# A change to a kernel

A Trainium2 kernel in Tile. Each change is traced through the code before it is run; then its result is given, and at the end why.

## The inputs

From the reference program:

~~~python
D_MODEL = 1024
BATCH = 1
SEQ = 256
DEPTH = 4
N_MIXERS = 3
N_RET = (DEPTH + 2) // 3
N_MOBA = (DEPTH + 1) // 3
N_DIFF = DEPTH // 3
RET_HEADS = 4
RET_DK = D_MODEL // RET_HEADS
RET_DV = 2 * RET_DK
RET_CHUNK = 128
ROPE_BASE = 10000.0
ATTN_HEADS = 16
HEAD_DIM = D_MODEL // ATTN_HEADS
MOBA_BLOCK = 256
MOBA_TOPK = 3
MOBA_Q_CHUNK = 16
DIFF_HEADS = ATTN_HEADS // 2
DIFF_V_DIM = 2 * HEAD_DIM
ATTN_Q_BLOCK = 128
REL_BUCKETS = 32
REL_MAX_EXACT = REL_BUCKETS // 2
REL_MAX_DISTANCE = 1024
D_FF = 4 * D_MODEL
EPS = 1e-6
NEG = -1e30
kernel_name = "hybrid_retention_moba_diffattn_trunk"
_drawn_inputs = setup_inputs
def setup_inputs(seed: int = 0) -> dict:
    key = jax.random.key(seed)
    ks = jax.random.split(key, 18)
    def nrm(k, shape, scale):
        return jax.random.normal(k, shape, jnp.float32) * scale
    D = D_MODEL
    ret_in = 2 * RET_HEADS * RET_DK + 2 * RET_HEADS * RET_DV
    return {
        "x": nrm(ks[0], (BATCH, SEQ, D), 1.0),
        "rel_bias": nrm(ks[1], (REL_BUCKETS, ATTN_HEADS), 0.5),
        "norm1": 1.0 + nrm(ks[2], (DEPTH, D), 0.02),
        "norm2": 1.0 + nrm(ks[3], (DEPTH, D), 0.02),
        "w_up": nrm(ks[4], (DEPTH, D, D_FF), D ** -0.5),
        "w_down": nrm(ks[5], (DEPTH, D_FF, D), D_FF ** -0.5),
        "ret_w_in": nrm(ks[6], (N_RET, D, ret_in), D ** -0.5),
        "ret_w_out": nrm(ks[7], (N_RET, RET_HEADS * RET_DV, D), (RET_HEADS * RET_DV) ** -0.5),
        "moba_w_in": nrm(ks[8], (N_MOBA, D, 3 * ATTN_HEADS * HEAD_DIM), D ** -0.5),
        "moba_q_norm": 1.0 + nrm(ks[9], (N_MOBA, HEAD_DIM), 0.02),
        "moba_k_norm": 1.0 + nrm(ks[10], (N_MOBA, HEAD_DIM), 0.02),
        "moba_w_out": nrm(ks[11], (N_MOBA, ATTN_HEADS * HEAD_DIM, D), (ATTN_HEADS * HEAD_DIM) ** -0.5),
        "diff_w_in": nrm(ks[12], (N_DIFF, D, 3 * ATTN_HEADS * HEAD_DIM), D ** -0.5),
        "diff_q_norm": 1.0 + nrm(ks[13], (N_DIFF, HEAD_DIM), 0.02),
        "diff_k_norm": 1.0 + nrm(ks[14], (N_DIFF, HEAD_DIM), 0.02),
        "diff_lambda": nrm(ks[15], (N_DIFF, 4, HEAD_DIM), 0.1),
        "diff_subln": 1.0 + nrm(ks[16], (N_DIFF, DIFF_V_DIM), 0.02),
        "diff_w_out": nrm(ks[17], (N_DIFF, DIFF_HEADS * DIFF_V_DIM, D), (DIFF_HEADS * DIFF_V_DIM) ** -0.5),
    }
def setup_inputs(seed=0):
    import zlib
    import numpy as np
    out = dict(_drawn_inputs(seed))
    spreads = {}
    factors = {'moba_q_norm': 8.0,
     'moba_k_norm': 8.0,
     'diff_q_norm': 8.0,
     'diff_k_norm': 8.0,
     'diff_subln': 8.0}
    for name, (base, spread) in spreads.items():
        noise = np.random.default_rng([zlib.crc32(name.encode()), seed]).standard_normal(out[name].shape)
        drawn = base * np.exp(spread * noise) if base else spread * noise
        out[name] = __import__('jax').numpy.asarray(drawn.astype(out[name].dtype))
    for name, factor in factors.items():
        out[name] = (out[name] * factor).astype(out[name].dtype)
    return out
~~~

## The kernel

This version passes the check below.

~~~python
import math
from contextlib import ExitStack
import numpy as np
import concourse.bass as bass
import concourse.tile as tile
from concourse import mybir
from concourse._compat import with_exitstack
F32 = mybir.dt.float32
F32R = mybir.dt.float32r
I32 = mybir.dt.int32
AF = mybir.ActivationFunctionType
OP = mybir.AluOpType
AX = mybir.AxisListType
P = 128
S = 256
D = 1024
DEPTH = 4
DFF = 4096
KC = D // P
RH, RDK, RDV = 4, 256, 512
AH, HD = 16, 64
NB_REL = 32
EPS = 1e-6
NEG = -1e30
GL = 384
ROWS = 96
@with_exitstack
def trunk(ctx, tc, x_in, rel_bias, norm1, norm2, w_up, w_down, ret_w_in, ret_w_out,
          moba_w_in, moba_q_norm, moba_k_norm, moba_w_out,
          diff_w_in, diff_q_norm, diff_k_norm, diff_lambda, diff_subln, diff_w_out,
          c_ident, c_rot, c_decay, c_bucket, c_mask, out):
    nc = tc.nc
    PE, ACT, DVE, POOL = nc.tensor, nc.scalar, nc.vector, nc.gpsimd
    PSUM = bass.MemoryType.PSUM
    const = ctx.enter_context(tc.tile_pool(name="const", bufs=1))
    wp = ctx.enter_context(tc.tile_pool(name="wp", bufs=1))
    mp = ctx.enter_context(tc.tile_pool(name="mp", bufs=1))
    pm = ctx.enter_context(tc.tile_pool(name="pm", bufs=4, space=PSUM))
    pa = ctx.enter_context(tc.tile_pool(name="pa", bufs=4, space=PSUM))
    dram = ctx.enter_context(tc.tile_pool(name="dram", bufs=1, space=bass.MemoryType.DRAM))
    ctx.enter_context(tc.manual_schedule())
    NRAW, NPC, LA = 3, 5, 4
    def mm_bank(name):
        return pm.tile([P, 512], F32, tag="mm", name=name)
    def aux_bank(name):
        return pa.tile([P, 512], F32, tag="aux", name=name)
    pending = []
    clock = [0, 0]
    def later(n, fn, *a):
        clock[1] += 1
        pending.append((clock[0] + n, clock[1], fn, a))
    def run_due():
        while True:
            due = sorted(p for p in pending if p[0] <= clock[0])
            if not due:
                return
            p = due[0]
            pending.remove(p)
            p[2](*p[3])
    def tick():
        clock[0] += 1
        run_due()
    specs = []
    def ap2(w, off, dims):
        return bass.AP(tensor=w.tensor, offset=w.offset + off, ap=dims)
    def spec_a(w, base, pitch, c0):
        specs.append((ap2(w, base + c0, [[pitch, P], [P * pitch, 8], [1, 256]]), 8, 256))
    def spec_b(w, base, pitch, c0):
        for kh in range(2):
            specs.append((ap2(w, base + kh * 512 * pitch + c0,
                              [[pitch, P], [P * pitch, 4], [1, 512]]), 4, 512))
    def spec_o(w, base, r0):
        specs.append((ap2(w, base + r0 * D, [[D, P], [P * D, 2], [1, D]]), 2, D))
    def spec_mlp(l):
        def up(s):
            spec_a(w_up, l * D * DFF, DFF, s * 256)
        def down(s):
            spec_o(w_down, l * DFF * D, s * 256)
        up(0)
        for s in range(16):
            if s + 1 < 16:
                up(s + 1)
            down(s)
    for l in range(DEPTH):
        j = l // 3
        if l % 3 == 0:
            pitch, base = 6144, j * D * 6144
            for h in range(RH):
                spec_a(ret_w_in, base, pitch, h * 256)
                spec_a(ret_w_in, base, pitch, 1024 + h * 256)
                spec_b(ret_w_in, base, pitch, 2048 + h * 512)
                spec_b(ret_w_in, base, pitch, 4096 + h * 512)
            for s in range(8):
                spec_o(ret_w_out, j * 2048 * D, s * 256)
        else:
            wi, wo = (moba_w_in, moba_w_out) if l % 3 == 1 else (diff_w_in, diff_w_out)
            for c in (0, 1024, 2048, 512, 1536, 2560):
                spec_b(wi, j * D * 3072, 3072, c)
            for s in range(4):
                spec_o(wo, j * D * D, s * 256)
        spec_mlp(l)
    raws, pieces = {}, {}
    nxt = [0, 0, 0]
    def load_raw():
        i = nxt[0]
        if i >= len(specs):
            return
        nxt[0] += 1
        src, a, b = specs[i]
        raws[i] = wp.tile([P, a, b], F32, tag="raw", name="raw", bufs=NRAW)
        nc.sync.dma_start(raws[i], src)
    def split_piece():
        i = nxt[1]
        r = i // 2
        if r >= len(specs):
            return
        nxt[1] += 1
        _, a, b = specs[r]
        half = raws[r][:, (i % 2) * (a // 2):(i % 2 + 1) * (a // 2), :]
        hi = wp.tile([P, a // 2, b], F32R, tag="hi", name="whi", bufs=NPC)
        lo = wp.tile([P, a // 2, b], F32R, tag="lo", name="wlo", bufs=NPC)
        ACT.activation(hi, half, AF.Copy)
        DVE.tensor_tensor(lo, half, hi.bitcast(F32), op=OP.subtract)
        pieces[i] = (hi, lo)
        if i % 2 == 1:
            load_raw()
    def advance():
        while nxt[1] <= nxt[2] + LA and nxt[1] // 2 < len(specs):
            split_piece()
    def take():
        p = pieces.pop(nxt[2])
        nxt[2] += 1
        return p
    ident = const.tile([P, P], F32, name="ident")
    ACT.dma_start(ident, c_ident)
    rows = mp.tile([P, P], F32, tag="pt", name="rows", bufs=6)
    DVE.memset(rows, 0.0)
    X = const.tile([P, 2, D], F32, name="X")
    xf = x_in.rearrange("b s d -> (b s) d")
    for t in range(2):
        nc.sync.dma_start(X[:, t, :], xf[t * P:(t + 1) * P, :])
    ACT.dma_start(rows[0:32, :], norm1.rearrange("l (c p) -> (l c) p", p=P))
    ACT.dma_start(rows[32:64, :], norm2.rearrange("l (c p) -> (l c) p", p=P))
    for i, w in enumerate((moba_q_norm, moba_k_norm, diff_q_norm, diff_k_norm)):
        for g in range(2):
            POOL.dma_start(rows[64 + i:65 + i, g * HD:(g + 1) * HD], w)
    POOL.dma_start(rows[68:69, :], diff_subln)
    for _ in range(NRAW):
        load_raw()
    rot = const.tile([P, 2, S], F32, name="rot")
    ACT.dma_start(rot, c_rot.rearrange("a p s -> p a s"))
    decay = const.tile([P, RH, S], F32, name="decay")
    ACT.dma_start(decay, c_decay.rearrange("h p s -> p h s"))
    rb = const.tile([NB_REL, AH], F32, name="rb")
    POOL.dma_start(rb, rel_bias)
    cos_b = rot[:, 0:1, :].to_broadcast([P, 2, S])
    sin_b = rot[:, 1:2, :].to_broadcast([P, 2, S])
    W = const.tile([P, P], F32, name="W")
    wps = aux_bank("wps")
    PE.transpose(wps[:, :P], rows, ident)
    DVE.tensor_copy(W, wps[:, :P])
    qsc = const.tile([P, 4], F32, name="qsc")
    lam_init = 0.8 - 0.6 * math.exp(-0.3 * 2)
    DVE.tensor_scalar(qsc[:, 0:1], W[:, 64:65], HD ** -0.5, None, op0=OP.mult)
    DVE.tensor_scalar(qsc[:, 1:2], W[:, 66:67], HD ** -0.5, None, op0=OP.mult)
    DVE.tensor_scalar(qsc[:, 2:3], W[:, 68:69], 1.0 - lam_init, None, op0=OP.mult)
    def wn(l, which, k):
        c = 32 * which + l * KC + k
        return W[:, c:c + 1]
    def small(name, shape):
        return mp.tile(shape, F32, tag="sm_" + name, name=name, bufs=3)
    def rsqrt(y, v, name):
        t = small(name + "_t", list(v.shape))
        DVE.tensor_scalar(y.bitcast(I32), v.bitcast(I32), -0.5, 1597463007.0, op0=OP.mult, op1=OP.add)
        for _ in range(3):
            DVE.tensor_tensor(t, y, y, op=OP.mult)
            DVE.scalar_tensor_tensor(t, t, -0.5, v, op0=OP.mult, op1=OP.mult)
            DVE.scalar_tensor_tensor(y, t, 1.5, y, op0=OP.add, op1=OP.mult)
    junk = const.tile([P, D], mybir.dt.bfloat16, name="junk")
    st = {}
    def norm_new():
        st["hi"] = mp.tile([P, KC, S], F32R, tag="xhi", name="xhi")
        st["lo"] = mp.tile([P, KC, S], F32R, tag="xlo", name="xlo")
    def norm_quarter(l, which, c, t):
        ps = aux_bank("xt")
        for i in range(4):
            k = c * 4 + i
            PE.transpose(ps[:, i * P:(i + 1) * P], X[:, t, k * P:(k + 1) * P], ident)
        for i in range(4):
            k = c * 4 + i
            hi = st["hi"][:, k, t * P:(t + 1) * P]
            src = ps[:, i * P:(i + 1) * P]
            ACT.activation(hi, src, AF.Copy, scale=wn(l, which, k))
            DVE.scalar_tensor_tensor(st["lo"][:, k, t * P:(t + 1) * P], src, wn(l, which, k),
                                     hi.bitcast(F32), op0=OP.mult, op1=OP.subtract)
    def rms(which):
        ss = small("ss", [P, 2])
        for t in range(2):
            ACT.activation(junk, X[:, t, :], AF.Square, accum_out=ss[:, t:t + 1])
        me = small("me", [P, 2])
        DVE.tensor_scalar(me, ss, 1.0 / D, EPS, op0=OP.mult, op1=OP.add)
        st["me"] = me
        r2 = small("r2", [P, 2])
        DVE.reciprocal(r2, me)
        st["r2"] = r2
        if which == 0:
            r = small("r", [P, 2])
            rsqrt(r, me, "r")
            st["r"] = r
    def passes(ps, ah, al, bh, bl, first, last):
        PE.matmul(ps, lhsT=ah, rhs=bh, start=first, stop=False, skip_group_check=True)
        PE.matmul(ps, lhsT=ah, rhs=bl, start=False, stop=False, skip_group_check=True)
        PE.matmul(ps, lhsT=al, rhs=bh, start=False, stop=last, skip_group_check=True)
    def mm_a(ps, half, first_of_phase=False):
        advance()
        hi, lo = take()
        for m in range(2):
            for kk in range(4):
                k = half * 4 + kk
                passes(ps[:, m * S:(m + 1) * S], hi[:, kk, m * P:(m + 1) * P], lo[:, kk, m * P:(m + 1) * P],
                       st["hi"][:, k, :], st["lo"][:, k, :],
                       half == 0 and m == 0 and kk == 0, half == 1 and m == 1 and kk == 3)
            if first_of_phase and m == 0:
                tick()
        tick()
    def mm_b(pst, q):
        advance()
        hi, lo = take()
        for kk in range(2):
            k = q * 2 + kk
            for t in range(2):
                tt = slice(t * P, (t + 1) * P)
                passes(pst[t], st["hi"][:, k, tt], st["lo"][:, k, tt], hi[:, kk, :], lo[:, kk, :],
                       q == 0 and kk == 0, q == 3 and kk == 1)
    QUARTERS = ((0, 0), (0, 1), (1, 0), (1, 1))
    def acc_new():
        st["acc"] = {q: mm_bank("acc") for q in QUARTERS}
    def mm_o(q, piece, src, first, last):
        c, t = q
        hi, lo = piece
        uh, ul = src
        tt = slice(t * P, (t + 1) * P)
        cc = slice(c * 512, (c + 1) * 512)
        passes(st["acc"][q], uh[:, tt], ul[:, tt], hi[:, 0, cc], lo[:, 0, cc], first, last)
    def out_piece(src, first):
        advance()
        pc = take()
        for q in QUARTERS:
            mm_o(q, pc, src, first, False)
        tick()
    def finish(srcs, r2, nxt_norm):
        advance()
        pcs = [take() for _ in srcs]
        if nxt_norm is not None:
            norm_new()
        for q in QUARTERS:
            for i, (pc, src) in enumerate(zip(pcs, srcs)):
                mm_o(q, pc, src, False, i == len(srcs) - 1)
            c, t = q
            xs = X[:, t, c * 512:(c + 1) * 512]
            ps = st["acc"][q]
            if r2 is None:
                DVE.tensor_tensor(xs, ps, xs, op=OP.add)
            else:
                DVE.scalar_tensor_tensor(xs, ps, r2[:, t:t + 1], xs, op0=OP.mult, op1=OP.add)
            if nxt_norm is None:
                nc.sync.dma_start(out.rearrange("b s d -> (b s) d")[t * P:(t + 1) * P, c * 512:(c + 1) * 512], xs)
            else:
                later(1, norm_quarter, nxt_norm[0], nxt_norm[1], c, t)
            if q != QUARTERS[-1]:
                tick()
        if nxt_norm is not None:
            later(4, rms, nxt_norm[1])
    def mlp(l):
        U = {}
        def act_u(s, ps):
            u = mp.tile([P, 512], F32, tag="t2k", name="u", bufs=4)
            ACT.activation(u, ps, AF.Relu)
            DVE.scalar_tensor_tensor(u, ps, 0.0, u, op0=OP.max, op1=OP.mult)
            uh = mp.tile([P, 2, S], F32R, tag="uh", name="uh", bufs=2)
            ul = mp.tile([P, 2, S], F32R, tag="ul", name="ul", bufs=2)
            uf = u.rearrange("p (m s) -> p m s", m=2)
            ACT.activation(uh, uf, AF.Copy)
            DVE.tensor_tensor(ul, uf, uh.bitcast(F32), op=OP.subtract)
            U[s] = [(uh[:, m, :], ul[:, m, :]) for m in range(2)]
        def up(s):
            ps = aux_bank("up")
            mm_a(ps, 0, s == 0)
            mm_a(ps, 1)
            act_u(s, ps)
        up(0)
        acc = False
        for s in range(16):
            if s + 1 < 16:
                up(s + 1)
            if not acc:
                acc_new()
                acc = True
            if s < 15:
                for m in range(2):
                    out_piece(U[s][m], s == 0 and m == 0)
                del U[s]
            else:
                finish(U[s], st["r2"], (l + 1, 0) if l + 1 < DEPTH else None)
    def retention(l):
        OT = {}
        def rotary(ps, dst):
            v = ps.rearrange("p (m s) -> p m s", m=2)
            a = mp.tile([P, 2, S], F32, tag="t2k", name="ra", bufs=4)
            b = mp.tile([P, 2, S], F32, tag="t2k", name="rb_", bufs=4)
            DVE.tensor_tensor(a, v, cos_b, op=OP.mult)
            DVE.tensor_tensor(b, v, sin_b, op=OP.mult)
            DVE.tensor_tensor(dst[:, 0, :], a[:, 0, :], b[:, 1, :], op=OP.subtract)
            DVE.tensor_tensor(dst[:, 1, :], b[:, 0, :], a[:, 1, :], op=OP.add)
        def scores(h, e):
            ps = aux_bank("s")
            qk = e["qk"]
            for jt, (o, n) in enumerate(((0, S), (P, P))):
                c0 = jt * S
                for c in range(2):
                    PE.matmul(ps[:, c0:c0 + n], lhsT=qk[:, 2 + c, jt * P:(jt + 1) * P],
                              rhs=qk[:, c, o:S], start=c == 0, stop=c == 1)
            s = mp.tile([P, GL], F32, tag="pt", name="s", bufs=6)
            for jt, n in ((0, S), (1, P)):
                c0 = jt * S
                DVE.scalar_tensor_tensor(s[:, c0:c0 + n], ps[:, c0:c0 + n], st["r2"][:, jt:jt + 1],
                                         decay[:, h, :n], op0=OP.mult, op1=OP.mult)
            e["s"] = s
        def av(h, e):
            s, v = e["s"], e["v"]
            o = [aux_bank("o") for _ in range(2)]
            PE.matmul(o[0], lhsT=s[:, 0:P], rhs=v[:, 0, :], start=True, stop=True)
            PE.matmul(o[1], lhsT=s[:, P:S], rhs=v[:, 0, :], start=True, stop=False)
            PE.matmul(o[1], lhsT=s[:, S:GL], rhs=v[:, 1, :], start=False, stop=True)
            so = small("so", [P, 2])
            for t in range(2):
                ACT.activation(junk[:, :512], o[t], AF.Square, accum_out=so[:, t:t + 1])
            m = small("om", [P, 2])
            DVE.tensor_tensor(m, so, st["r2"], op=OP.mult)
            DVE.tensor_scalar(m, m, 1.0 / RDV, EPS, op0=OP.mult, op1=OP.add)
            f = small("of", [P, 2])
            rsqrt(f, m, "of")
            DVE.tensor_tensor(f, f, st["r"], op=OP.mult)
            e["o"], e["f"] = o, f
        def gate(h, e, pst):
            g = mp.tile([P, 2, 512], F32, tag="p4k", name="g", bufs=6)
            for t in range(2):
                r = st["r"][:, t:t + 1]
                ACT.activation(g[:, t, :], pst[t], AF.Sigmoid, scale=r)
                DVE.scalar_tensor_tensor(g[:, t, :], pst[t], r, g[:, t, :], op0=OP.mult, op1=OP.mult)
            e["g"] = g
        def gated(h, e, t):
            go = mp.tile([P, 512], F32, tag="t2k", name="go", bufs=4)
            DVE.scalar_tensor_tensor(go, e["o"][t], e["f"][:, t:t + 1], e["g"][:, t, :],
                                     op0=OP.mult, op1=OP.mult)
            e["go", t] = go
        def to_feat(h, e, t):
            if h not in OT:
                OT[h] = (mp.tile([P, 4, S], F32R, tag="ot%d" % h, name="oh"),
                         mp.tile([P, 4, S], F32R, tag="ol%d" % h, name="ol"))
            ps = aux_bank("oT")
            for i in range(4):
                PE.transpose(ps[:, i * P:(i + 1) * P], e["go", t][:, i * P:(i + 1) * P], ident)
            v = ps.rearrange("p (i s) -> p i s", i=4)
            hi = OT[h][0][:, :, t * P:(t + 1) * P]
            lo = OT[h][1][:, :, t * P:(t + 1) * P]
            ACT.activation(hi, v, AF.Copy)
            DVE.tensor_tensor(lo, v, hi.bitcast(F32), op=OP.subtract)
        for h in range(RH):
            e = {}
            qk = mp.tile([P, 4, S], F32, tag="p4k", name="qk", bufs=6)
            e["qk"] = qk
            for w in range(2):
                ps = aux_bank("qk")
                mm_a(ps, 0, h == 0 and w == 0)
                mm_a(ps, 1)
                rotary(ps, qk[:, 2 * w:2 * w + 2, :])
            later(2, scores, h, e)
            for w in range(2):
                pst = [mm_bank("vg") for _ in range(2)]
                for q in range(4):
                    mm_b(pst, q)
                    tick()
                if w == 0:
                    v = mp.tile([P, 2, 512], F32, tag="p4k", name="v", bufs=6)
                    for t in range(2):
                        ACT.activation(v[:, t, :], pst[t], AF.Copy)
                    e["v"] = v
                    later(1, av, h, e)
                else:
                    gate(h, e, pst)
                    for t in range(2):
                        gated(h, e, t)
                        later(2, to_feat, h, e, t)
        acc_new()
        for c in range(14):
            h, i = divmod(c, 4)
            out_piece((OT[h][0][:, i, :], OT[h][1][:, i, :]), c == 0)
        finish([(OT[3][0][:, i, :], OT[3][1][:, i, :]) for i in (2, 3)], None, (l, 1))
    BT = {}
    def build_bias():
        g = dram.tile([AH, GL], F32, name="gd")
        bk = mp.tile([NB_REL, GL], F32, tag="pt", name="bk", bufs=6)
        POOL.dma_start(bk, c_bucket)
        msk = mp.tile([AH, GL], F32, tag="pt", name="msk", bufs=6)
        POOL.dma_start(msk, bass.AP(tensor=c_mask.tensor, offset=c_mask.offset, ap=[[0, AH], [1, GL]]))
        ps = aux_bank("gps")
        PE.matmul(ps[:AH, :GL], lhsT=rb, rhs=bk, start=True, stop=True)
        gs = mp.tile([AH, GL], F32, tag="pt", name="gs", bufs=6)
        DVE.tensor_tensor(gs, ps[:AH, :GL], msk, op=OP.add)
        POOL.dma_start(g, gs)
        for b in range(4):
            BT[b] = mp.tile([P, 4, S], F32, tag="ot%d" % b if b < 2 else "ol%d" % (b - 2), name="bt")
            POOL.dma_start(BT[b], bass.AP(tensor=g.tensor, offset=g.offset + b * 4 * GL,
                                          ap=[[1, P], [GL, 4], [1, S]]))
    def lambda_full():
        lam = mp.tile([P, 4, HD], F32, tag="pt", name="lam", bufs=6)
        POOL.dma_start(lam, bass.AP(tensor=diff_lambda.tensor, offset=diff_lambda.offset,
                                    ap=[[0, P], [HD, 4], [1, HD]]))
        d = small("ld", [P, 2])
        for i in range(2):
            DVE.scalar_tensor_tensor(junk[:, :HD], lam[:, 2 * i, :], 1.0, lam[:, 2 * i + 1, :],
                                     op0=OP.mult, op1=OP.mult, accum_out=d[:, i:i + 1])
        ACT.activation(d, d, AF.Exp)
        nl = const.tile([P, 1], F32, name="nl")
        DVE.tensor_tensor(nl, d[:, 1:2], d[:, 0:1], op=OP.subtract)
        DVE.tensor_scalar(nl, nl, -lam_init, None, op0=OP.add)
        st["nl"] = nl
    def attention(l):
        diff = l % 3 == 2
        if not BT:
            build_bias()
        QT = [mp.tile([P, 4, S], F32, tag="p4k", name="qT", bufs=6) for _ in range(2)]
        KZ = [mp.tile([P, 4, 2, S], F32, tag="kz%d" % b, name="kz") for b in range(2)]
        for b in range(2):
            POOL.memset(KZ[b][0:HD, :, 1, :], 0.0)
            POOL.memset(KZ[b][HD:P, :, 0, :], 0.0)
        V = [mp.tile([P, D], F32, tag="p4k", name="vt", bufs=6) for _ in range(2)]
        OT = [(mp.tile([P, 4, S], F32R, tag="ot%d" % (2 + b), name="oh"),
               mp.tile([P, 4, S], F32R, tag="ol%d" % (2 + b), name="ol")) for b in range(2)]
        if diff:
            lambda_full()
        qs = qsc[:, 1:2] if diff else qsc[:, 0:1]
        ks = W[:, 67:68] if diff else W[:, 65:66]
        PT, SM = {}, {}
        def qk_norm(b, isk, pst):
            ss = small("qss", [P, 2, 8])
            m = small("qm", [P, 2, 8])
            em = small("qem", [P, 2])
            DVE.tensor_scalar(em, st["me"], EPS, None, op0=OP.mult)
            for t in range(2):
                sq = mp.tile([P, 512], F32, tag="t2k", name="sq", bufs=4)
                ACT.activation(sq, pst[t], AF.Square)
                DVE.tensor_reduce(ss[:, t, :], sq.rearrange("p (h d) -> p h d", d=HD), axis=AX.X, op=OP.add)
            for t in range(2):
                DVE.tensor_scalar(m[:, t, :], ss[:, t, :], 1.0 / HD, em[:, t:t + 1], op0=OP.mult, op1=OP.add)
            f = small("qf", [P, 2, 8])
            rsqrt(f, m, "qf")
            qn = []
            for t in range(2):
                o = mp.tile([P, 512], F32, tag="t2k", name="qn", bufs=4)
                DVE.tensor_tensor(o.rearrange("p (h d) -> p h d", d=HD),
                                  pst[t].rearrange("p (h d) -> p h d", d=HD),
                                  f[:, t, :].unsqueeze(2).to_broadcast([P, 8, HD]), op=OP.mult)
                qn.append(o)
            later(2, qk_t, b, isk, qn)
        def qk_t(b, isk, qn):
            for t in range(2):
                ps = aux_bank("qkT")
                for i in range(4):
                    PE.transpose(ps[:, i * P:(i + 1) * P], qn[t][:, i * P:(i + 1) * P], ident)
                v = ps.rearrange("p (i s) -> p i s", i=4)
                tt = slice(t * P, (t + 1) * P)
                if isk:
                    ACT.activation(KZ[b][0:HD, :, 0, tt], v[0:HD], AF.Copy, scale=ks[0:HD])
                    DVE.tensor_scalar(KZ[b][HD:P, :, 1, tt], v[HD:P], ks[HD:P], None, op0=OP.mult)
                else:
                    ACT.activation(QT[b][:, :, tt], v, AF.Copy, scale=qs)
            if isk:
                for i in range(4):
                    later(1 + i, softmax, b, i)
        def softmax(b, i):
            p = b * 4 + i
            nm = small("nm", [P, 2, 2])
            sm = mp.tile([P, 2, 2], F32, tag="smx", name="sm", bufs=12)
            E = []
            for qt in range(2):
                n = (qt + 1) * P
                ps = aux_bank("sc").rearrange("p (h k) -> p h k", h=2)
                PE.matmul(ps[:, :, :n], lhsT=QT[b][:, i, qt * P:(qt + 1) * P], rhs=KZ[b][:, i, :, :n],
                          start=True, stop=True)
                e = mp.tile([P, 2, n], F32, tag="e%d" % qt, name="e", bufs=3)
                E.append(e)
                for hh in range(2):
                    h = 2 * p + hh
                    DVE.tensor_tensor_reduce(e[:, hh, :], ps[:, hh, :n], BT[h // 4][:, h % 4, n - 1::-1],
                                             -1.0, 3e38, OP.add, OP.min, accum_out=nm[:, qt, hh:hh + 1])
                    ACT.activation(e[:, hh, :], e[:, hh, :], AF.Exp, bias=nm[:, qt, hh:hh + 1], scale=-1.0,
                                   accum_out=sm[:, qt, hh:hh + 1])
            SM[p] = sm
            later(1, probs, p, E, sm)
        def probs(p, E, sm):
            rs = small("rs", [P, 2, 2])
            DVE.reciprocal(rs, sm)
            if diff:
                c = small("dc", [P, 2])
                DVE.scalar_tensor_tensor(c, sm[:, :, 0], st["nl"], rs[:, :, 1], op0=OP.mult, op1=OP.mult)
                for qt in range(2):
                    DVE.scalar_tensor_tensor(E[qt][:, 0, :], E[qt][:, 1, :], c[:, qt:qt + 1], E[qt][:, 0, :],
                                             op0=OP.mult, op1=OP.add)
            else:
                for qt in range(2):
                    for hh in range(2):
                        DVE.tensor_scalar(E[qt][:, hh, :], E[qt][:, hh, :], rs[:, qt, hh:hh + 1], None, op0=OP.mult)
            later(1, probs_t, p, E)
        def probs_t(p, E):
            PT[p] = []
            for hh in range(1 if diff else 2):
                ps = aux_bank("pT")
                PE.transpose(ps[:, 0:P], E[0][:, hh, :], ident)
                PE.transpose(ps[:, P:S], E[1][:, hh, 0:P], ident)
                PE.transpose(ps[:, S:GL], E[1][:, hh, P:S], ident)
                s = mp.tile([P, GL], F32, tag="pt", name="pT", bufs=6)
                if hh == 0:
                    ACT.activation(s, ps[:, :GL], AF.Copy)
                else:
                    DVE.tensor_copy(s, ps[:, :GL])
                PT[p].append(s)
            ready(p)
        avq = []
        vdone = set()
        def ready(p):
            avq.append(p)
            pump()
        def pump():
            while avq and avq[0] // 4 in vdone:
                p = avq.pop(0)
                later(1, av_diff if diff else av_moba, p)
        def av_moba(p):
            ps = aux_bank("oT")
            for kt in range(2):
                for hh in range(2):
                    c0 = (2 * p + hh) * HD
                    PE.matmul(ps[hh * HD:(hh + 1) * HD, kt * P:S], lhsT=V[kt][:, c0:c0 + HD],
                              rhs=PT[p][hh][:, kt * S:kt * P + S], start=kt == 0, stop=kt == 1,
                              skip_group_check=True)
            b, i = divmod(p, 4)
            hi, lo = OT[b][0][:, i, :], OT[b][1][:, i, :]
            ACT.activation(hi, ps[:, :S], AF.Copy)
            DVE.tensor_tensor(lo, ps[:, :S], hi.bitcast(F32), op=OP.subtract)
        def av_diff(p):
            ps = aux_bank("od")
            s = PT[p][0]
            vs = slice(p * P, (p + 1) * P)
            PE.matmul(ps[:, 0:P], lhsT=s[:, 0:P], rhs=V[0][:, vs], start=True, stop=True)
            PE.matmul(ps[:, P:S], lhsT=s[:, P:S], rhs=V[0][:, vs], start=True, stop=False)
            PE.matmul(ps[:, P:S], lhsT=s[:, S:GL], rhs=V[1][:, vs], start=False, stop=True)
            so = small("so", [P, 2])
            for qt in range(2):
                ACT.activation(junk[:, :P], ps[:, qt * P:(qt + 1) * P], AF.Square, accum_out=so[:, qt:qt + 1])
            s1 = SM[p][:, :, 0]
            m = small("om", [P, 2])
            DVE.scalar_tensor_tensor(m, s1, EPS, s1, op0=OP.mult, op1=OP.mult)
            DVE.scalar_tensor_tensor(m, so, 1.0 / P, m, op0=OP.mult, op1=OP.add)
            f = small("of", [P, 2])
            rsqrt(f, m, "of")
            on = mp.tile([P, 2, P], F32, tag="on", name="on", bufs=2)
            for qt in range(2):
                DVE.tensor_scalar(on[:, qt, :], ps[:, qt * P:(qt + 1) * P], f[:, qt:qt + 1], None, op0=OP.mult)
            later(1, od_t, p, on)
        def od_t(p, on):
            ps = aux_bank("oT")
            for qt in range(2):
                PE.transpose(ps[:, qt * P:(qt + 1) * P], on[:, qt, :], ident)
            b, i = divmod(p, 4)
            hi, lo = OT[b][0][:, i, :], OT[b][1][:, i, :]
            ACT.activation(hi, ps[:, :S], AF.Copy, scale=qsc[:, 2:3])
            DVE.scalar_tensor_tensor(lo, ps[:, :S], qsc[:, 2:3], hi.bitcast(F32), op0=OP.mult, op1=OP.subtract)
        for idx, (kind, b) in enumerate(((0, 0), (1, 0), (2, 0), (0, 1), (1, 1), (2, 1))):
            pst = [mm_bank("qkv") for _ in range(2)]
            for q in range(4):
                mm_b(pst, q)
                if q < 3:
                    tick()
            if kind < 2:
                qk_norm(b, kind, pst)
            else:
                for t in range(2):
                    ACT.activation(V[t][:, b * 512:(b + 1) * 512], pst[t], AF.Copy, scale=st["r"][:, t:t + 1])
                vdone.add(b)
                pump()
            tick()
        acc_new()
        srcs = [(OT[c // 4][0][:, c % 4, :], OT[c // 4][1][:, c % 4, :]) for c in range(8)]
        for c in range(6):
            out_piece(srcs[c], c == 0)
        finish(srcs[6:], None, (l, 1))
    norm_new()
    for c in range(2):
        for t in range(2):
            norm_quarter(0, 0, c, t)
    later(3, rms, 0)
    for l in range(DEPTH):
        if l % 3 == 0:
            retention(l)
        else:
            attention(l)
        mlp(l)
    assert not pending and not pieces, (pending, pieces)
_INS = ["x", "rel_bias", "norm1", "norm2", "w_up", "w_down", "ret_w_in", "ret_w_out",
        "moba_w_in", "moba_q_norm", "moba_k_norm", "moba_w_out",
        "diff_w_in", "diff_q_norm", "diff_k_norm", "diff_lambda", "diff_subln", "diff_w_out"]
def _consts():
    f = np.float32
    ident = np.eye(P, dtype=f)
    inv = f(10000.0) ** (-np.arange(0, RDK, 2, dtype=f) / f(RDK))
    ang = (np.arange(S, dtype=f)[None, :] * inv[:, None]).astype(f)
    rot = np.stack([np.cos(ang), np.sin(ang)]).astype(f)
    rel = np.arange(S)[None, :] - np.arange(P)[:, None]
    lg = np.log(f(1.0) - f(2.0) ** (f(-5.0) - np.arange(RH, dtype=f))).astype(np.float64)
    decay = np.where(rel[None] >= 0, np.exp(np.maximum(rel, 0)[None] * lg[:, None, None]), 0.0) * RDK ** -0.5
    dist = np.arange(GL) - 127
    n = np.maximum(dist, 0)
    nf = np.maximum(n, 1).astype(f)
    large = 16 + (np.log(nf / f(16)) / f(math.log(64.0)) * f(16)).astype(np.int32)
    bkt = np.where(n < 16, n, np.minimum(large, NB_REL - 1))
    onehot = ((np.arange(NB_REL)[:, None] == bkt[None]) & (dist >= 0)[None]).astype(f)
    mask = np.where(dist >= 0, 0.0, NEG).astype(f)[None]
    return {"c_ident": ident, "c_rot": rot, "c_decay": decay.astype(f), "c_bucket": onehot, "c_mask": mask}
def kernel(**inputs):
    import concourse.bacc as _bacc
    from concourse.bass_utils import run_bass_kernel_spmd as _run
    nc = _bacc.Bacc("TRN2", target_bir_lowering=False, num_devices=1)
    arrays, args = {}, []
    given = [(n, inputs[n]) for n in _INS] + list(_consts().items())
    for name, a in given:
        a = np.ascontiguousarray(a)
        arrays[f"in_{name}_dram"] = a
        args.append(nc.dram_tensor(f"in_{name}_dram", a.shape, mybir.dt.from_np(a.dtype), kind="ExternalInput").ap())
    args.append(nc.dram_tensor("out_0_dram", (1, S, D), F32, kind="ExternalOutput").ap())
    with tile.TileContext(nc) as tc:
        trunk(tc, *args)
    r = _run(nc, [arrays], core_ids=[0])
    return r.results[0]["out_0_dram"]
~~~

## The check

Each version is built for the chip and then run in the instruction-level simulator with its race detector on. The run must end, and the outputs must be finite and agree with the reference within bounds. A version can fail by a data race, a semaphore race, a deadlock, NaN or inf, wrong values, a read of memory that it has not written, or a refusal by the build. The simulator fills memory that was never written with NaN and refuses most reads of bytes that still belong to an earlier tile. Tile gives a tile its slot at its first write; tiles of one tag take their slots in the order in which the code first writes them, while other ready work may be reordered; a deadlock over slots is found when the kernel is built.

## Change 1, to the kernel above

~~~diff
--- before.py
+++ after.py
@@ -28,7 +28,7 @@
 def trunk(ctx, tc, x_in, rel_bias, norm1, norm2, w_up, w_down, ret_w_in, ret_w_out,
           moba_w_in, moba_q_norm, moba_k_norm, moba_w_out,
           diff_w_in, diff_q_norm, diff_k_norm, diff_lambda, diff_subln, diff_w_out,
-          c_ident, c_rot, c_decay, c_bucket, c_mask, out):
+          c_ident, c_rd, c_bucket, c_mask, out):
     nc = tc.nc
     PE, ACT, DVE, POOL = nc.tensor, nc.scalar, nc.vector, nc.gpsimd
     PSUM = bass.MemoryType.PSUM
@@ -39,7 +39,7 @@
     pa = ctx.enter_context(tc.tile_pool(name="pa", bufs=4, space=PSUM))
     dram = ctx.enter_context(tc.tile_pool(name="dram", bufs=1, space=bass.MemoryType.DRAM))
     ctx.enter_context(tc.manual_schedule())
-    NRAW, NPC, LA = 3, 5, 4
+    NRAW, NPC, LA = 3, 6, 5
     def mm_bank(name):
         return pm.tile([P, 512], F32, tag="mm", name=name)
     def aux_bank(name):
@@ -94,7 +94,7 @@
                 spec_o(ret_w_out, j * 2048 * D, s * 256)
         else:
             wi, wo = (moba_w_in, moba_w_out) if l % 3 == 1 else (diff_w_in, diff_w_out)
-            for c in (0, 1024, 2048, 512, 1536, 2560):
+            for c in (0, 1024, 512, 1536, 2048, 2560):
                 spec_b(wi, j * D * 3072, 3072, c)
             for s in range(4):
                 spec_o(wo, j * D * D, s * 256)
@@ -132,38 +132,40 @@
         nxt[2] += 1
         return p
     ident = const.tile([P, P], F32, name="ident")
-    ACT.dma_start(ident, c_ident)
-    rows = mp.tile([P, P], F32, tag="pt", name="rows", bufs=6)
-    DVE.memset(rows, 0.0)
+    rows = mp.tile([HD, P], F32, tag="t2k", name="rows", bufs=4)
     X = const.tile([P, 2, D], F32, name="X")
     xf = x_in.rearrange("b s d -> (b s) d")
+    ACT.dma_start(ident, c_ident)
+    nc.sync.dma_start(X[:, 0, 0:512], xf[0:P, 0:512])
+    ACT.dma_start(rows[0:32, :], norm1.rearrange("l (c p) -> (l c) p", p=P))
+    nc.sync.dma_start(X[:, 1, 0:512], xf[P:S, 0:512])
+    ACT.dma_start(rows[32:64, :], norm2.rearrange("l (c p) -> (l c) p", p=P))
+    load_raw()
     for t in range(2):
-        nc.sync.dma_start(X[:, t, :], xf[t * P:(t + 1) * P, :])
-    ACT.dma_start(rows[0:32, :], norm1.rearrange("l (c p) -> (l c) p", p=P))
-    ACT.dma_start(rows[32:64, :], norm2.rearrange("l (c p) -> (l c) p", p=P))
+        nc.sync.dma_start(X[:, t, 512:D], xf[t * P:(t + 1) * P, 512:D])
+    for _ in range(1, NRAW):
+        load_raw()
+    rb = const.tile([NB_REL, AH], F32, name="rb")
+    POOL.dma_start(rb, rel_bias)
+    rows2 = mp.tile([8, P], F32, tag="t2k", name="rows2", bufs=4)
+    POOL.memset(rows2, 0.0)
     for i, w in enumerate((moba_q_norm, moba_k_norm, diff_q_norm, diff_k_norm)):
         for g in range(2):
-            POOL.dma_start(rows[64 + i:65 + i, g * HD:(g + 1) * HD], w)
-    POOL.dma_start(rows[68:69, :], diff_subln)
-    for _ in range(NRAW):
-        load_raw()
-    rot = const.tile([P, 2, S], F32, name="rot")
-    ACT.dma_start(rot, c_rot.rearrange("a p s -> p a s"))
-    decay = const.tile([P, RH, S], F32, name="decay")
-    ACT.dma_start(decay, c_decay.rearrange("h p s -> p h s"))
-    rb = const.tile([NB_REL, AH], F32, name="rb")
-    POOL.dma_start(rb, rel_bias)
-    cos_b = rot[:, 0:1, :].to_broadcast([P, 2, S])
-    sin_b = rot[:, 1:2, :].to_broadcast([P, 2, S])
-    W = const.tile([P, P], F32, name="W")
+            POOL.dma_start(rows2[i:i + 1, g * HD:(g + 1) * HD], w)
+    POOL.dma_start(rows2[4:5, :], diff_subln)
+    W = const.tile([P, HD + 8], F32, name="W")
     wps = aux_bank("wps")
-    PE.transpose(wps[:, :P], rows, ident)
-    DVE.tensor_copy(W, wps[:, :P])
+    PE.transpose(wps[:, :HD], rows, ident[:HD, :HD])
+    DVE.tensor_copy(W[:, :HD], wps[:, :HD])
     qsc = const.tile([P, 4], F32, name="qsc")
     lam_init = 0.8 - 0.6 * math.exp(-0.3 * 2)
-    DVE.tensor_scalar(qsc[:, 0:1], W[:, 64:65], HD ** -0.5, None, op0=OP.mult)
-    DVE.tensor_scalar(qsc[:, 1:2], W[:, 66:67], HD ** -0.5, None, op0=OP.mult)
-    DVE.tensor_scalar(qsc[:, 2:3], W[:, 68:69], 1.0 - lam_init, None, op0=OP.mult)
+    def head_weights():
+        wps2 = aux_bank("wps2")
+        PE.transpose(wps2[:, :8], rows2, ident[:8, :8])
+        DVE.tensor_copy(W[:, HD:HD + 8], wps2[:, :8])
+        DVE.tensor_scalar(qsc[:, 0:1], W[:, 64:65], HD ** -0.5, None, op0=OP.mult)
+        DVE.tensor_scalar(qsc[:, 1:2], W[:, 66:67], HD ** -0.5, None, op0=OP.mult)
+        DVE.tensor_scalar(qsc[:, 2:3], W[:, 68:69], 1.0 - lam_init, None, op0=OP.mult)
     def wn(l, which, k):
         c = 32 * which + l * KC + k
         return W[:, c:c + 1]
@@ -182,17 +184,19 @@
         st["hi"] = mp.tile([P, KC, S], F32R, tag="xhi", name="xhi")
         st["lo"] = mp.tile([P, KC, S], F32R, tag="xlo", name="xlo")
     def norm_quarter(l, which, c, t):
-        ps = aux_bank("xt")
-        for i in range(4):
-            k = c * 4 + i
-            PE.transpose(ps[:, i * P:(i + 1) * P], X[:, t, k * P:(k + 1) * P], ident)
-        for i in range(4):
-            k = c * 4 + i
-            hi = st["hi"][:, k, t * P:(t + 1) * P]
-            src = ps[:, i * P:(i + 1) * P]
-            ACT.activation(hi, src, AF.Copy, scale=wn(l, which, k))
-            DVE.scalar_tensor_tensor(st["lo"][:, k, t * P:(t + 1) * P], src, wn(l, which, k),
-                                     hi.bitcast(F32), op0=OP.mult, op1=OP.subtract)
+        tt = slice(t * P, (t + 1) * P)
+        for pair in range(2):
+            ps = aux_bank("xt")
+            for i in range(2):
+                k = c * 4 + pair * 2 + i
+                PE.transpose(ps[:, i * P:(i + 1) * P], X[:, t, k * P:(k + 1) * P], ident)
+            for i in range(2):
+                k = c * 4 + pair * 2 + i
+                ACT.activation(st["hi"][:, k, tt], ps[:, i * P:(i + 1) * P], AF.Copy, scale=wn(l, which, k))
+            for i in range(2):
+                k = c * 4 + pair * 2 + i
+                DVE.scalar_tensor_tensor(st["lo"][:, k, tt], ps[:, i * P:(i + 1) * P], wn(l, which, k),
+                                         st["hi"][:, k, tt].bitcast(F32), op0=OP.mult, op1=OP.subtract)
     def rms(which):
         ss = small("ss", [P, 2])
         for t in range(2):
@@ -220,10 +224,10 @@
                 passes(ps[:, m * S:(m + 1) * S], hi[:, kk, m * P:(m + 1) * P], lo[:, kk, m * P:(m + 1) * P],
                        st["hi"][:, k, :], st["lo"][:, k, :],
                        half == 0 and m == 0 and kk == 0, half == 1 and m == 1 and kk == 3)
-            if first_of_phase and m == 0:
-                tick()
+                if first_of_phase and m == 0 and kk == 1:
+                    tick()
         tick()
-    def mm_b(pst, q):
+    def mm_b(pst, q, first_of_phase=False):
         advance()
         hi, lo = take()
         for kk in range(2):
@@ -232,6 +236,8 @@
                 tt = slice(t * P, (t + 1) * P)
                 passes(pst[t], st["hi"][:, k, tt], st["lo"][:, k, tt], hi[:, kk, :], lo[:, kk, :],
                        q == 0 and kk == 0, q == 3 and kk == 1)
+            if first_of_phase and kk == 0:
+                tick()
     QUARTERS = ((0, 0), (0, 1), (1, 0), (1, 1))
     def acc_new():
         st["acc"] = {q: mm_bank("acc") for q in QUARTERS}
@@ -249,7 +255,6 @@
             mm_o(q, pc, src, first, False)
         tick()
     def finish(srcs, r2, nxt_norm):
-        advance()
         pcs = [take() for _ in srcs]
         if nxt_norm is not None:
             norm_new()
@@ -277,8 +282,8 @@
             u = mp.tile([P, 512], F32, tag="t2k", name="u", bufs=4)
             ACT.activation(u, ps, AF.Relu)
             DVE.scalar_tensor_tensor(u, ps, 0.0, u, op0=OP.max, op1=OP.mult)
-            uh = mp.tile([P, 2, S], F32R, tag="uh", name="uh", bufs=2)
-            ul = mp.tile([P, 2, S], F32R, tag="ul", name="ul", bufs=2)
+            uu = mp.tile([P, 4, S], F32R, tag="p4k", name="uu", bufs=6)
+            uh, ul = uu[:, 0:2, :], uu[:, 2:4, :]
             uf = u.rearrange("p (m s) -> p m s", m=2)
             ACT.activation(uh, uf, AF.Copy)
             DVE.tensor_tensor(ul, uf, uh.bitcast(F32), op=OP.subtract)
@@ -296,14 +301,20 @@
             if not acc:
                 acc_new()
                 acc = True
-            if s < 15:
+            if s < 14:
                 for m in range(2):
                     out_piece(U[s][m], s == 0 and m == 0)
                 del U[s]
+            elif s == 14:
+                out_piece(U[s][0], False)
             else:
-                finish(U[s], st["r2"], (l + 1, 0) if l + 1 < DEPTH else None)
+                finish([U[14][1]] + U[15], st["r2"], (l + 1, 0) if l + 1 < DEPTH else None)
     def retention(l):
         OT = {}
+        kd = mp.tile([P, 8, S], F32, tag="kd", name="kd")
+        ACT.dma_start(kd[:, 0:6, :], c_rd.rearrange("a p s -> p a s"))
+        cos_b = kd[:, 0:1, :].to_broadcast([P, 2, S])
+        sin_b = kd[:, 1:2, :].to_broadcast([P, 2, S])
         def rotary(ps, dst):
             v = ps.rearrange("p (m s) -> p m s", m=2)
             a = mp.tile([P, 2, S], F32, tag="t2k", name="ra", bufs=4)
@@ -320,11 +331,11 @@
                 for c in range(2):
                     PE.matmul(ps[:, c0:c0 + n], lhsT=qk[:, 2 + c, jt * P:(jt + 1) * P],
                               rhs=qk[:, c, o:S], start=c == 0, stop=c == 1)
-            s = mp.tile([P, GL], F32, tag="pt", name="s", bufs=6)
+            s = mp.tile([P, GL], F32, tag="pe", name="s", bufs=9)
             for jt, n in ((0, S), (1, P)):
                 c0 = jt * S
                 DVE.scalar_tensor_tensor(s[:, c0:c0 + n], ps[:, c0:c0 + n], st["r2"][:, jt:jt + 1],
-                                         decay[:, h, :n], op0=OP.mult, op1=OP.mult)
+                                         kd[:, 2 + h, :n], op0=OP.mult, op1=OP.mult)
             e["s"] = s
         def av(h, e):
             s, v = e["s"], e["v"]
@@ -393,20 +404,20 @@
                         gated(h, e, t)
                         later(2, to_feat, h, e, t)
         acc_new()
-        for c in range(14):
+        for c in range(13):
             h, i = divmod(c, 4)
             out_piece((OT[h][0][:, i, :], OT[h][1][:, i, :]), c == 0)
-        finish([(OT[3][0][:, i, :], OT[3][1][:, i, :]) for i in (2, 3)], None, (l, 1))
+        finish([(OT[3][0][:, i, :], OT[3][1][:, i, :]) for i in (1, 2, 3)], None, (l, 1))
     BT = {}
     def build_bias():
         g = dram.tile([AH, GL], F32, name="gd")
-        bk = mp.tile([NB_REL, GL], F32, tag="pt", name="bk", bufs=6)
+        bk = mp.tile([NB_REL, GL], F32, tag="pe", name="bk", bufs=9)
         POOL.dma_start(bk, c_bucket)
-        msk = mp.tile([AH, GL], F32, tag="pt", name="msk", bufs=6)
+        msk = mp.tile([AH, GL], F32, tag="pe", name="msk", bufs=9)
         POOL.dma_start(msk, bass.AP(tensor=c_mask.tensor, offset=c_mask.offset, ap=[[0, AH], [1, GL]]))
         ps = aux_bank("gps")
         PE.matmul(ps[:AH, :GL], lhsT=rb, rhs=bk, start=True, stop=True)
-        gs = mp.tile([AH, GL], F32, tag="pt", name="gs", bufs=6)
+        gs = mp.tile([AH, GL], F32, tag="pe", name="gs", bufs=9)
         DVE.tensor_tensor(gs, ps[:AH, :GL], msk, op=OP.add)
         POOL.dma_start(g, gs)
         for b in range(4):
@@ -414,7 +425,7 @@
             POOL.dma_start(BT[b], bass.AP(tensor=g.tensor, offset=g.offset + b * 4 * GL,
                                           ap=[[1, P], [GL, 4], [1, S]]))
     def lambda_full():
-        lam = mp.tile([P, 4, HD], F32, tag="pt", name="lam", bufs=6)
+        lam = mp.tile([P, 4, HD], F32, tag="pe", name="lam", bufs=9)
         POOL.dma_start(lam, bass.AP(tensor=diff_lambda.tensor, offset=diff_lambda.offset,
                                     ap=[[0, P], [HD, 4], [1, HD]]))
         d = small("ld", [P, 2])
@@ -431,10 +442,15 @@
         if not BT:
             build_bias()
         QT = [mp.tile([P, 4, S], F32, tag="p4k", name="qT", bufs=6) for _ in range(2)]
-        KZ = [mp.tile([P, 4, 2, S], F32, tag="kz%d" % b, name="kz") for b in range(2)]
-        for b in range(2):
-            POOL.memset(KZ[b][0:HD, :, 1, :], 0.0)
-            POOL.memset(KZ[b][HD:P, :, 0, :], 0.0)
+        KZ = {}
+        if "kz" not in st:
+            st["kz"] = mp.tile([P, 4, 2, S], F32, tag="kd", name="kz")
+            POOL.memset(st["kz"][0:HD, :, 1, :], 0.0)
+            POOL.memset(st["kz"][HD:P, :, 0, :], 0.0)
+        KZ[0] = KZ[1] = st["kz"]
+        t0 = clock[0]
+        def at(tk, fn, *a):
+            later(max(t0 + tk - clock[0], 0), fn, *a)
         V = [mp.tile([P, D], F32, tag="p4k", name="vt", bufs=6) for _ in range(2)]
         OT = [(mp.tile([P, 4, S], F32R, tag="ot%d" % (2 + b), name="oh"),
                mp.tile([P, 4, S], F32R, tag="ol%d" % (2 + b), name="ol")) for b in range(2)]
@@ -443,6 +459,7 @@
         qs = qsc[:, 1:2] if diff else qsc[:, 0:1]
         ks = W[:, 67:68] if diff else W[:, 65:66]
         PT, SM = {}, {}
+        SM0, AV0 = (13, 20), (20, 24)
         def qk_norm(b, isk, pst):
             ss = small("qss", [P, 2, 8])
             m = small("qm", [P, 2, 8])
@@ -463,7 +480,7 @@
                                   pst[t].rearrange("p (h d) -> p h d", d=HD),
                                   f[:, t, :].unsqueeze(2).to_broadcast([P, 8, HD]), op=OP.mult)
                 qn.append(o)
-            later(2, qk_t, b, isk, qn)
+            later(3, qk_t, b, isk, qn)
         def qk_t(b, isk, qn):
             for t in range(2):
                 ps = aux_bank("qkT")
@@ -478,19 +495,19 @@
                     ACT.activation(QT[b][:, :, tt], v, AF.Copy, scale=qs)
             if isk:
                 for i in range(4):
-                    later(1 + i, softmax, b, i)
+                    at(SM0[b] + i, softmax, b, i)
         def softmax(b, i):
             p = b * 4 + i
             nm = small("nm", [P, 2, 2])
             sm = mp.tile([P, 2, 2], F32, tag="smx", name="sm", bufs=12)
-            E = []
+            ee = mp.tile([P, 2 * GL], F32, tag="pe", name="e", bufs=9)
+            E = [ee[:, 0:S].rearrange("p (h k) -> p h k", h=2), ee[:, S:].rearrange("p (h k) -> p h k", h=2)]
             for qt in range(2):
                 n = (qt + 1) * P
                 ps = aux_bank("sc").rearrange("p (h k) -> p h k", h=2)
                 PE.matmul(ps[:, :, :n], lhsT=QT[b][:, i, qt * P:(qt + 1) * P], rhs=KZ[b][:, i, :, :n],
                           start=True, stop=True)
-                e = mp.tile([P, 2, n], F32, tag="e%d" % qt, name="e", bufs=3)
-                E.append(e)
+                e = E[qt]
                 for hh in range(2):
                     h = 2 * p + hh
                     DVE.tensor_tensor_reduce(e[:, hh, :], ps[:, hh, :n], BT[h // 4][:, h % 4, n - 1::-1],
@@ -515,27 +532,19 @@
             later(1, probs_t, p, E)
         def probs_t(p, E):
             PT[p] = []
+            pp = mp.tile([P, 2, GL], F32, tag="pe", name="pT", bufs=9)
             for hh in range(1 if diff else 2):
                 ps = aux_bank("pT")
                 PE.transpose(ps[:, 0:P], E[0][:, hh, :], ident)
                 PE.transpose(ps[:, P:S], E[1][:, hh, 0:P], ident)
                 PE.transpose(ps[:, S:GL], E[1][:, hh, P:S], ident)
-                s = mp.tile([P, GL], F32, tag="pt", name="pT", bufs=6)
+                s = pp[:, hh, :]
                 if hh == 0:
                     ACT.activation(s, ps[:, :GL], AF.Copy)
                 else:
                     DVE.tensor_copy(s, ps[:, :GL])
                 PT[p].append(s)
-            ready(p)
-        avq = []
-        vdone = set()
-        def ready(p):
-            avq.append(p)
-            pump()
-        def pump():
-            while avq and avq[0] // 4 in vdone:
-                p = avq.pop(0)
-                later(1, av_diff if diff else av_moba, p)
+            at(AV0[p // 4] + p % 4, av_diff if diff else av_moba, p)
         def av_moba(p):
             ps = aux_bank("oT")
             for kt in range(2):
@@ -567,7 +576,7 @@
             on = mp.tile([P, 2, P], F32, tag="on", name="on", bufs=2)
             for qt in range(2):
                 DVE.tensor_scalar(on[:, qt, :], ps[:, qt * P:(qt + 1) * P], f[:, qt:qt + 1], None, op0=OP.mult)
-            later(1, od_t, p, on)
+            later(2, od_t, p, on)
         def od_t(p, on):
             ps = aux_bank("oT")
             for qt in range(2):
@@ -576,10 +585,10 @@
             hi, lo = OT[b][0][:, i, :], OT[b][1][:, i, :]
             ACT.activation(hi, ps[:, :S], AF.Copy, scale=qsc[:, 2:3])
             DVE.scalar_tensor_tensor(lo, ps[:, :S], qsc[:, 2:3], hi.bitcast(F32), op0=OP.mult, op1=OP.subtract)
-        for idx, (kind, b) in enumerate(((0, 0), (1, 0), (2, 0), (0, 1), (1, 1), (2, 1))):
+        for idx, (kind, b) in enumerate(((0, 0), (1, 0), (0, 1), (1, 1), (2, 0), (2, 1))):
             pst = [mm_bank("qkv") for _ in range(2)]
             for q in range(4):
-                mm_b(pst, q)
+                mm_b(pst, q, idx == 0 and q == 0)
                 if q < 3:
                     tick()
             if kind < 2:
@@ -587,19 +596,18 @@
             else:
                 for t in range(2):
                     ACT.activation(V[t][:, b * 512:(b + 1) * 512], pst[t], AF.Copy, scale=st["r"][:, t:t + 1])
-                vdone.add(b)
-                pump()
             tick()
         acc_new()
         srcs = [(OT[c // 4][0][:, c % 4, :], OT[c // 4][1][:, c % 4, :]) for c in range(8)]
-        for c in range(6):
+        for c in range(5):
             out_piece(srcs[c], c == 0)
-        finish(srcs[6:], None, (l, 1))
+        finish(srcs[5:], None, (l, 1))
     norm_new()
     for c in range(2):
         for t in range(2):
             norm_quarter(0, 0, c, t)
     later(3, rms, 0)
+    later(10, head_weights)
     for l in range(DEPTH):
         if l % 3 == 0:
             retention(l)
@@ -626,7 +634,7 @@
     bkt = np.where(n < 16, n, np.minimum(large, NB_REL - 1))
     onehot = ((np.arange(NB_REL)[:, None] == bkt[None]) & (dist >= 0)[None]).astype(f)
     mask = np.where(dist >= 0, 0.0, NEG).astype(f)[None]
-    return {"c_ident": ident, "c_rot": rot, "c_decay": decay.astype(f), "c_bucket": onehot, "c_mask": mask}
+    return {"c_ident": ident, "c_rd": np.concatenate([rot, decay.astype(f)]), "c_bucket": onehot, "c_mask": mask}
 def kernel(**inputs):
     import concourse.bacc as _bacc
     from concourse.bass_utils import run_bass_kernel_spmd as _run
~~~

### Trace

1. Hunks in order.
- Signature: `c_rot`, `c_decay` become `c_rd`.
- `NPC, LA` become 6, 5 (tags `hi`, `lo`).
- Weight order: both V blocks move last.
- Start: `rows` becomes [64,128] in `t2k`; `rows2` [8,128] is new in `t2k`; X loads in column halves; `W` becomes [128,72]; `head_weights` is deferred.
- `norm_quarter`: two aux banks of two transposes each.
- `mm_a` ticks after kk 1; `mm_b` gains an optional extra tick.
- `finish` drops `advance()`; callers pass three sources.
- `uh`, `ul` become views of `uu` (`p4k`).
- Retention: tile `kd` holds rot and decay.
- Tags `pt`, `e0`, `e1` become `pe`, 9 slots.
- Attention: one `kz` in tag `kd`, clock-based `at`, `SM0, AV0 = (13, 20), (20, 24)`, queue `avq`/`vdone`/`pump` removed, loop reordered.
- `_consts`: the concatenation.

2. Piece supply. `while nxt[1] <= nxt[2] + LA` leaves six pieces ready, the current one included. The last `out_piece` takes one, so five remain. `finish` takes three without `advance()`, so `pieces.pop` finds them: in the MLP at s=15, `[U[14][1]] + U[15]`; in retention c=13,14,15; in attention 5,6,7. Six live pieces equal NPC=6. The next `advance()` splits again only after these takes. Closed.

3. Space. Per partition: `rot` and `decay` free 6 KiB; two `kz` of 8 KiB become one `kd` of 8 KiB; `uh` and `ul` free 8; `hi`/`lo` gain 8; `pt` plus `e` of 18 KiB become 27. The net is a fall, even before the smaller `W`. Closed.

4. Start-up. `rows[0:32]` and `rows[32:64]` are both loaded, so the 64-row transpose reads only written bytes. `rows2` is zeroed by `POOL.memset` before its DMAs; rows 5 to 7 are therefore zero. Transposes use `ident[:8, :8]` and `ident[:HD, :HD]`, matching contraction sizes. `W` column 64 onward is written by `head_weights` at clock 10, during layer 0, and outside `head_weights` is read first in layer 1. Does `rows2`, held until clock 10, block `t2k`? At h=0, `ra`, `rb_` take two slots beside `rows` and `rows2`; at w=1 the slots of `rows`, `ra`, `rb_` have been released, so two are free without `rows2`. Closed, allocation being from free slots.

5. `kd`: `c_rd` is [6,128,256] and fills `kd[:, 0:6, :]`. `cos_b` is plane 0, `sin_b` plane 1, decay planes 2 to 5, read as `kd[:, 2 + h, :n]`. Planes 6 and 7 are never read. Closed.

6. `norm_quarter` reads `ps[:, i*P:...]` with i in 0,1, both just transposed into. The scale columns of `wn` lie below 64. Legal; PSUM is read as a single tensor input by VectorE, with the other input in SBUF. Closed.

7. The attention clock, relative to `t0 = clock[0]`, taken before any tick of the phase. `mm_b(pst, q, idx == 0 and q == 0)` runs `if first_of_phase and kk == 0: tick()` once.
- idx 0 (Q0): extra tick 1, q0 →2, q1 →3, q2 →4; `qk_norm` at 4; closing tick 5.
- idx 1 (K0): 6, 7, 8; `qk_norm` at 8; 9.
- idx 2 (Q1): 10, 11, 12; norm at 12; 13.
- idx 3 (K1): 14, 15, 16; norm at 16; 17.
- idx 4 (V0): q0 →18, q1 →19, q2 →20; q3; evacuation at 20; 21.
- idx 5 (V1): 22, 23, 24; evacuation at 24; 25.

8. Shared `kz`. `later(3, qk_t, ...)` places the K0 transposes at 11 and K1 at 19. `softmax(0, i)` runs at 13..16 and `softmax(1, i)` at 20..23. So all block 0 reads of `kz` are traced before the K1 writes at 19, and all block 1 reads after. Q1 arrives at 15. The zero halves are never overwritten: K writes hit `[0:HD, :, 0]` and `[HD:P, :, 1]` only. Closed; reuse in layer 2 also holds, and layer 3 replaces it with a new `kd`.

9. `pe` liveness: per head pair an `ee` lives about two ticks after its softmax, and a `pp` until its AV. `pp` of pairs 0..3 appear at 15..18 and are consumed at 20..23, while `ee` of the next block begins at 20. At most about four `pp` plus three `ee` with a new one fit nine. Closed.

10. AV against V. The old code gated this with `while avq and avq[0] // 4 in vdone`. The new code relies on `at(AV0[p // 4] + p % 4, ...)`. For p=0: `softmax` at 13, `probs` at 14, `probs_t` at 15, which calls `at(20, av_moba, 0)`, entering `pending` with due time t0+20. Is V block 0 written before clock 20's due work runs?

11. Clock 20 is reached by the tick after q2 of idx 4 (step 7). That tick calls `run_due()`, whose test is `p[0] <= clock[0]`, so `av_moba(0)` runs there. The V evacuation, `ACT.activation(V[t][:, b * 512:(b + 1) * 512], pst[t], AF.Copy, ...)`, stands after the whole q loop, past q3. So `lhsT=V[kt][:, c0:c0 + HD]` with c0=0 and 64 is read before any write of the new tiles `V[0]` and `V[1]`. They do not even have a slot at that point, since their first write comes later.

12. Check on the count: dropping the extra tick would put the V0 evacuation at 19 and the closing tick at 20, making 20 and 24 exact. The extra tick is real, because idx 0 passes `True` for q=0 and kk==0 is visited once. Nothing else adjusts t0: `at` computes `t0 + tk - clock[0]`, so the due time is absolute.

13. Other pairs. p=1..3 run at 21..23, after the V0 evacuation, in order. p=4 would be due at 24: `softmax(1,0)` at 20, `probs_t` at 22, then the tick after q2 of idx 5 reaches 24 before V1 columns 512:1024 are evacuated. So p=4 also reads unwritten columns of V, in both the MoBA and the differential layer.

14. Weighing. `finish`, `kd`, `kz` and the tags close. The certain fault, on every schedule because the code itself emits it in this order, is `av_moba(0)` in layer 1 reading V one tick before its writer is traced. No dependency can be recorded on a write that comes later in the program. The forecast is a read of memory never written, met first at layer 1; an unplaced tile might instead surface as a build error or a slot deadlock, which is less likely.

Verdict before the run: it reads memory that it has not written, or goes out of bounds (chance of passing: 3 in 100).

### Result

The version read memory that it had not written, or went out of bounds.

~~~text
RuntimeError: Attempt to read data for sbuf tensor vt_3532 (id: 463) accessed memory that's potentially conflicting with
  - uu_3107 (line 285, id: 411)
~~~

## Trying a fix

Steps 10 to 13 found it: vt_3532 is a V tile read before its first write, and its bytes still count as those of uu_3107, the `uu` tile made at line 285. Both entries of `AV0` must come one tick later, after each V evacuation, keeping the extra tick.

~~~diff
--- before.py
+++ after.py
@@ -460,5 +460,5 @@
         ks = W[:, 67:68] if diff else W[:, 65:66]
         PT, SM = {}, {}
-        SM0, AV0 = (13, 20), (20, 24)
+        SM0, AV0 = (13, 20), (21, 25)
         def qk_norm(b, isk, pst):
             ss = small("qss", [P, 2, 8])
~~~

Pairs 0 and 4 now run in the closing ticks 21 and 25, just after the evacuations at 20 and 24. The last `av_moba` falls at 28; the last `od_t` falls at 30, in the fifth `out_piece` tick and before `finish` reads it. At most about seven `pe` tiles live against nine slots. The main remaining risk is tag `on`: three tiles overlap on two slots, but for pairs 0 to 3 that order was already there when the failing version built. Chance of passing: 88 in 100.

The patched version passed the check.

The pass confirms that tracing the reads after both evacuations cures the fault, in the simulator only: the patched version was not run on a chip. "Both entries of `AV0` must come one tick later" is too strong: what the V reads need is an order behind the evacuations, which a readiness gate can give too. Pairs 1 to 3 and 5 to 7 also move a tick later, although their reads already followed the writes; nothing else of the change is given up.

## Why change 1 failed

The rule comes from the code: a read depends only on writes traced before it, so a consumer placed by the clock must be due at a tick after its producer's line. Before the change `vdone` and `pump()` held these lines in order: a pair could wait in `avq`, but its `av_moba` or `av_diff` was not given to `later` before its block's evacuation had been traced.

A chip would be harmed too: by the emitted order the matmul multiplies stale `uu` bytes (not run).

The trace in hindsight. Steps 10 to 12 decided it, and the tick count of step 7 recounts exactly.

One slip, in step 14: "reading V one tick before its writer is traced". Both happen at clock 20: the read in the tick after q2, the evacuation after q3 and before the tick to 21.

The result settles step 14's open doubt: the build placed the tile, and the simulator refused the read, so neither a build error nor a slot deadlock came first.

Step 13's second fault, pair 4 at 24 before columns 512:1024 are evacuated, follows from the code but was not run by itself; the patched version has it no longer, since that read moves to 25. The pass agrees with the closed steps on `kd`, `kz`, `pe` and `finish`, for the simulator only.

To carry over. When a readiness gate is replaced by fixed clock offsets, recount every tick up to each producer's emission, including any extra tick the same change adds, and check that each consumer's due tick comes after the line that writes its operand.
